# A change to a kernel

A Trainium2 kernel in raw Bass. Each change is traced through the code before it is run; then its result is given, and at the end why.

## The inputs

From the reference program:

~~~python
D_MODEL = 1024
BATCH = 1
SEQ = 256
DEPTH = 2
N_A_LAYERS = DEPTH // 2
N_B_LAYERS = DEPTH - N_A_LAYERS
RMS_EPS = 1e-6
GATED_NORM_EPS = 1e-5
SSM_EXPAND = 2
SSM_D_INNER = SSM_EXPAND * D_MODEL
SSM_HEAD_DIM = 64
SSM_N_HEADS = SSM_D_INNER // SSM_HEAD_DIM
SSM_N_GROUPS = 8
SSM_D_STATE = 128
SSM_CONV = 4
SSM_CHUNK = 128
SSM_CONV_DIM = SSM_D_INNER + 2 * SSM_N_GROUPS * SSM_D_STATE
SSM_IN_DIM = SSM_D_INNER + SSM_CONV_DIM + SSM_N_HEADS
ATT_PATTERNS = ((128, 1), (512, 4), (2048, 16))
ATT_N_GROUPS = len(ATT_PATTERNS)
ATT_HEAD_DIM = 128
ATT_HEADS_PER_GROUP = 8
ATT_KV_HEADS_PER_GROUP = 2
ATT_Q_DIM = ATT_N_GROUPS * ATT_HEADS_PER_GROUP * ATT_HEAD_DIM
ATT_KV_DIM = ATT_N_GROUPS * ATT_KV_HEADS_PER_GROUP * ATT_HEAD_DIM
ATT_OUT_DIM = ATT_HEADS_PER_GROUP * ATT_HEAD_DIM
ROPE_DIM = ATT_HEAD_DIM // 4
ROPE_THETA = 500000.0
FFN_DIM = 2816
FFN_CONV = 3
CHUNK = 64
RET_HEADS = 4
RET_QK_DIM = 256
RET_V_DIM = 512
RET_QK_W = RET_HEADS * RET_QK_DIM
def setup_inputs(seed=0):
    out = dict(first_inputs(seed))
    for name, value in second_inputs(seed + 1).items():
        if name != "x":
            out[name + "_2"] = value
    return out
def setup_inputs(seed=0):
    import zlib
    import numpy as np
    out = dict(_drawn_inputs(seed))
    spreads = {}
    factors = {'ssm_conv_b': 2.733,
     'ssm_d': 5.885,
     'ssm_norm': 3.941,
     'kv_norm': 8.0,
     'b_norm': 8.0,
     'ffn_norm': 3.376,
     'b_gate_2': 8.0,
     'ret_gn_g_2': 6.129,
     'conv_ln_g_2': 5.001,
     'conv_ln_b_2': 5.593,
     'b_conv_out_2': 3.33,
     'norm_xattn_g_2': 8.0,
     'norm_mem_g_2': 8.0,
     'norm_ffn_g_2': 2.776,
     'ffn_dw_b_2': 4.089,
     'norm_final_g_2': 2.842}
    for name, (base, spread) in spreads.items():
        noise = np.random.default_rng([zlib.crc32(name.encode()), seed]).standard_normal(out[name].shape)
        drawn = base * np.exp(spread * noise) if base else spread * noise
        out[name] = __import__('jax').numpy.asarray(drawn.astype(out[name].dtype))
    for name, factor in factors.items():
        out[name] = (out[name] * factor).astype(out[name].dtype)
    return out
~~~

## The kernel

This version passes the check below. Parts that the changes do not touch are left out, as marked.

~~~python
from contextlib import ExitStack, contextmanager
import numpy as np
import concourse.bass as bass
import concourse.mybir as mybir
F32 = mybir.dt.float32
F32R = mybir.dt.float32r
I32 = mybir.dt.int32
ACT = mybir.ActivationFunctionType
ALU = mybir.AluOpType
AX_X = mybir.AxisListType.X
P = 128
T = 256
TT = T // P
D = 1024
DC = D // P
SSM_IN = 2048
SSM_C = SSM_IN // P
HEADS_S, HEAD_S = 32, 64
# ... lines 19 to 26 left out
ROPE = 32
ROPE_PAIRS = ATT_G * (ATT_KV + ATT_H) // 2
RH, RQK, RV = 4, 256, 512
RCHUNK = 64
CTAPS = 31
XH, XHD = 4, 256
LAYERS2 = 2
NORM_PIECES = 4
NEG = -1.0e30
ROUND = 1.5 * 2.0 ** 23
TURN_PARTS = (6.28125, 2029.0 / 2 ** 20, float(np.float32(2 * np.pi - 6.28125 - 2029.0 / 2 ** 20)))
HALF_TURN = float(np.nextafter(np.float32(np.pi), np.float32(0)))
WIDE = 2048
NARROW = (FC // 2) * P
RAW = 5
HI = 3
# ... lines 43 to 49 stand in the diff
    s += [("up_a", "feat", DC, FC, 0), ("down", "pair", FC // 2, 16, DC)]
    s += [("att_k", "feat", DC, 3, 0), ("att_v", "tok", DC, 3, DC), ("att_q", "feat", DC, 12, 2 * DC)]
    s += [("att_o", "feat", DC, 4, 0)]
    s += [("up_a", "feat", DC, FC, 0), ("down", "pair", FC // 2, 16, DC)]
    for _ in range(LAYERS2):
        s += [("glu", "feat", DC, 8, MIXER_AT), ("ret_q", "feat", DC, 4, MIXER_AT), ("ret_k", "feat", DC, 4, MIXER_AT),
              ("ret_v", "tok_pair", DC // 2, 8, MIXER_AT), ("ret_g", "feat", DC, 8, MIXER_AT),
              ("gates", "feat", DC, 8, MIXER_AT), ("ret_out", "deep", 16, 8, RET_AT), ("mem_k", "feat", DC, 4, MEM_AT), ("conv_out", "feat", DC, 4, CONV_AT),
              ("mix", "feat", DC, 4, MIX_AT)]
        s += [("mem_q", "feat", DC, 4, XN_AT), ("mem_v", "tok_pair", DC // 2, 4, MEM_AT), ("mem_o", "feat", DC, 4, HEADS_AT)]
        s += [("up_b", "feat", DC, FC, 0), ("down", "pair", FC // 2, 16, DC)]
    return s
class Seg:
    def __init__(self, name, kind, nk, units, chunk0, base, at):
        self.name, self.kind, self.nk, self.units, self.chunk0 = name, kind, nk, units, chunk0
        self.base, self.at = base, at
        self.size = NARROW if kind == "pair" else WIDE
def plan():
    segs, base, rows = [], 0, {WIDE: 0, NARROW: 0}
    for name, kind, nk, units, chunk0 in segments():
        s = Seg(name, kind, nk, units, chunk0, base, 0)
# ... lines 71 to 78 left out
        n, first = 0, s.base + s.peel
# ... lines 80 to 100 left out
class Engine:
# ... lines 102 to 110 left out
    def passed(self, sem, n):
        self.seen[sem] = self.seen.get(sem, 0) + n
# ... lines 113 to 119 left out
        before = dict(self.seen)
# ... lines 121 to 128 left out
    def sweep(self, seg, body, steps=None):
        for u in range(seg.peel):
            body(u, u)
        first = seg.peel
# ... lines 133 to 139 left out
def build(nc, dram):
# ... lines 141 to 143 left out
    elsewhere = (base_of("att_o")[0] + 2,)
    col, ncol = column_names()
    with ExitStack() as ctx:
# ... lines 147 to 158 left out
        in_hi, in_lo = in_both[:, :, 0], in_both[:, :, 1]
# ... lines 160 to 170 left out
        ARENA = 14400
# ... lines 172 to 182 left out
        xn = view(ARENA - 2048, DC, T)
# ... lines 184 to 247 left out
        acc_free = sem("acc_free")
# ... lines 249 to 263 left out
        inh_ready = sem("inh_ready")
        in_ready = sem("in_ready")
# ... lines 266 to 342 left out
        def walk():
# ... lines 344 to 349 left out
            take.next = lambda: left[0]
            return take
        n = NORM_PIECES
        pieces = [("norm", n), ("groups", GROUPS_S), ("norm", n), ("hid", FC)]
        pieces += [("norms", 2 * n), ("heads", ATT_H), ("norm", n), ("hid", FC)]
        pieces += LAYERS2 * [("norm", n), ("ret", 8), ("memory", n), ("conv", 2), ("mix", 4), ("xheads", XH),
                             ("norm", n), ("hid", FC)]
        piece, made, count = {}, {}, {"all": 0, "vector": 0, "pool": 0}
        for name, n in pieces:
            maker = "pool" if name in ("groups", "hid", "ret", "mix") else "vector"
            piece.setdefault(name, []).append(count["all"])
            made.setdefault(name, []).append(count[maker])
            count["all"] += n
# ... lines 363 to 369 stand in the diff
        def weights(g):
            return w_hi[g % HI], w_lo[g % RAW]
        def banks_of(g):
            return [acc[g % 4][:, m * T:(m + 1) * T] for m in range(2)]
        def scaled_units(nth):
            return EARLY * (nth + 1 - (nth > 4) - (nth > 7))
        def unit_bank(seg, j):
            return acc[(seg.base + j) % (2 if seg.name == "att_q" else 4)]
        def slots(first, n):
            at = first % IN_CHUNKS
            return slice(at, at + n)
        def wide_banks(g):
            first = g - g % 2
# ... lines 383 to 389 left out
        def stages(*first_stack, second):
            for stage in first_stack:
                stage()
            for l in range(LAYERS2):
                for stage in second(l):
                    stage()
# ... lines 396 to 402 left out
        def _(sp):
# ... lines 404 to 421 left out
            def rows(g):
# ... lines 423 to 430 left out
                for half in range(2):
                    sp.dma_start(e_off[g % 3][half * HEAD_S:(half + 1) * HEAD_S].rearrange("p (c l) -> p c l", c=2),
                                 src[1:2].rearrange("a (c k l) -> a k c l", c=2, k=2)[:, half].broadcast_to([HEAD_S, 2, P])
# ... lines 434 to 455 left out
            for s in segs:
# ... lines 457 to 460 left out
                if s.name == "up_a" and layer == 0 and s.base < 50:
# ... lines 462 to 471 left out
        def _(pe):
# ... lines 473 to 475 left out
            def parts(name, nth, n, each, low, per=1, first=0):
                high, made_low = piece[name][nth] + first, made[name][nth] + first
                return [(range(each * p, each * (p + 1)), high + per * (p + 1), low, made_low + per * (p + 1)) for p in range(n)]
            def units(name, second_half=None, after=None, needs=None, bank=None, within=None, early=None, early_at=0, stats=None, wide_tail=False):
# ... lines 480 to 484 left out
                def body(u, j):
# ... lines 486 to 498 left out
                    elif seg.name in ("up_a", "up_b") and j >= TWO_FROM:
# ... lines 500 to 503 left out
                    if seg.name == "att_q" and j >= 2:
# ... lines 505 to 507 left out
                    def product(m, k, w, moving, start=False, stop=False):
                        first = early_at if early is not None and j < EARLY else seg.chunk0
# ... lines 510 to 516 left out
                    if seg.name in ("up_a", "up_b") and TWO_FROM <= j < TWO_TO:
                        banks = two_banks(seg, j)
                        def both_inputs(m, ks):
                            for k in ks:
                                ins = mm(banks[m][:], hi[:, k, m * P:(m + 1) * P], in_both[:, seg.chunk0 + k].rearrange("p a l -> p (a l)"),
# ... lines 522 to 525 left out
                        for m in range(2):
                            for k in range(nk):
                                mm(banks[m][:, 0:T], lo[:, k, m * P:(m + 1) * P], in_hi[:, seg.chunk0 + k, :], start=False, stop=False)
                        for m in range(2):
                            last = both_inputs(m, range(1, nk))
                    elif side_by_side(seg.name, j, seg.units):
                        begins, ends = not (pair and j % 2), not pair or j % 2 == 1
                        def both_parts(ks):
                            for k in ks:
                                first = seg.chunk0 - (22 if seg.name == "ssm_out" and k >= 14 else 0)
# ... lines 536 to 543 left out
                        for k in range(nk):
                            if pair and j % 2 and k == nk - 3:
                                pe.wait_ge(gin_ready, second_half)
                            last = product(0, k, lo, in_hi)
                        if ends:
                            last = both_parts(range(1 if begins else 0, nk))
                    elif early == -1 and j == 0:
                        for m in range(tiles):
                            for k in range(nk):
# ... lines 553 to 561 left out
                                product(m, k, hi, in_hi, start=k == 0)
                            for k in range(nk):
                                if m == 0:
                                    pe.wait_ge(early_lo, k + 1)
                                product(m, k, hi, in_lo)
                            for k in range(nk):
# ... lines 568 to 571 left out
                                last = product(m, k, lo, in_hi, stop=k == nk - 1)
                    elif early is not None and j < EARLY:
                        for m in range(tiles):
                            for k in range(nk):
                                if j == 0 and m == 0:
                                    pe.wait_ge(early_hi, DC * (early + 1) + k + 1)
                                product(m, k, hi, in_hi, start=k == 0)
                                product(m, k, lo, in_hi)
                            for k in range(nk):
                                if j == 0 and m == 0:
                                    pe.wait_ge(early_lo, DC * (early + 1) + k + 1)
                                last = product(m, k, hi, in_lo, stop=k == nk - 1)
# ... lines 584 to 588 left out
                            if j == EARLY - 1 and m == 0 and early == -1:
                                pe.wait_ge(ssm_in, 16 * 3)
                                pe.wait_ge(val_ready, NORM_PIECES)
                                dt_products(0)
                    elif needs and j == (0 if early is None else EARLY):
                        for m in range(tiles):
                            for chunks, high, _, _ in needs:
                                if m == 0:
                                    pe.wait_ge(inh_ready, high)
                                for k in chunks:
                                    product(m, k, hi, in_hi, start=k == 0)
                                    product(m, k, lo, in_hi)
                            for chunks, _, low_sem, low in needs:
                                if m == 0:
                                    pe.wait_ge(low_sem, low)
                                for k in chunks:
                                    last = product(m, k, hi, in_lo, stop=k == nk - 1)
                    else:
                        for m in range(tiles):
                            for k in range(nk):
                                if pair and j % 2 and k == nk - 3:
                                    pe.wait_ge(gin_ready, second_half)
                                product(m, k, hi, in_hi, start=k == 0 and not (halves and j % 2))
                                product(m, k, hi, in_lo)
                                last = product(m, k, lo, in_hi, stop=k == nk - 1 and not (halves and j % 2 == 0))
# ... lines 614 to 618 left out
                def groups(u, pieces):
# ... lines 620 to 625 left out
                    for ready, signal in ((0, 1), (2, 3)):
                        for piece_of in pieces:
                            pe.wait_ge(inh_ready if ready == 0 else piece_of[2], piece_of[signal])
                            for k in piece_of[0]:
                                c = seg.chunk0 + k - (22 if k >= 14 else 0)
                                out = acc[g % 4][:, 0:T]
                                if ready == 0:
                                    mm(out, hi[:, k, :], in_hi[:, c, :], start=k == 0, stop=False)
                                    mm(out, lo[:, k, :], in_hi[:, c, :], start=False, stop=False)
                                else:
                                    last = mm(out, hi[:, k, :], in_lo[:, c, :], start=False, stop=k == nk - 1)
# ... lines 637 to 639 left out
            def some_chunks(seg, u, ks, back, high, low, low_sem=in_ready):
# ... lines 641 to 644 left out
                    pe.wait_ge(acc_free, g - back)
                hi, lo = (w[:].rearrange("p (k n) -> p k n", k=DC) for w in weights(g))
                pe.wait_ge(inh_ready, high)
                pe.wait_ge(low_sem, low)
                for m in range(2):
                    out, at = acc[g % 4][:, m * T:(m + 1) * T], slice(m * P, (m + 1) * P)
                    for k in ks:
                        c = seg.chunk0 + k
                        mm(out, hi[:, k, at], in_hi[:, c, :], start=k == 0 and m == 0, stop=False)
                        mm(out, hi[:, k, at], in_lo[:, c, :], start=False, stop=False)
                        last = mm(out, lo[:, k, at], in_hi[:, c, :], start=False, stop=k == DC - 1 and m == 1)
                if ks[-1] == DC - 1:
                    last.then_inc(unit_done, 1)
# ... lines 658 to 664 stand in the diff
                E.wait(sum_ready, 1 + DC)
                mm(pA[:, 0:T], ones[:], ssum, start=True, stop=True).then_inc(ssum_ready, 1)
            def two_norm_stats():
                E.wait(sum_ready, 1 + DC)
                pe.wait_ge(twice_ready, 1)
                mm(pA[:, T:2 * T], ones[:], ssum2, start=True, stop=True)
                mm(pA[:, 0:T], ones[:], ssum, start=True, stop=True).then_inc(ssum_ready, 1)
            def ssd_first(g):
                pe.wait_ge(silu_ready, 2 * g + 2)
                if g:
                    pe.wait_ge(m_v, g)
                    pe.wait_ge(copy_a, g)
                for t in range(TT):
# ... lines 678 to 684 left out
            def ssd_second(g):
# ... lines 686 to 690 left out
                for t in range(TT):
                    for h in range(4):
                        c, half = h // 2, h % 2 * HEAD_S
                        last = mm(pC[half:half + HEAD_S, (2 * c + t) * P:(2 * c + t + 1) * P], xdt[:, t, h, :],
# ... lines 695 to 719 left out
            def dt_products(t):
                for k in range(DC):
                    last = mm(pB[:, t * HEADS_S:(t + 1) * HEADS_S], xn[:, k, t * P:(t + 1) * P], w_dt[:, k, :],
# ... lines 723 to 727 left out
            def mamba():
# ... lines 729 to 762 left out
                E.passed(in_ready, NORM_PIECES)
                project("xbc", after=first_half, needs=parts("norm", 0, NORM_PIECES, DC // NORM_PIECES, in_ready),
                        early=-1, early_at=DC)
                E.passed(silu_ready, 16)
                project("z", after=second_half, within=within_second)
                early_groups = parts("groups", 0, 4, 2, gin_ready)
                late_groups = parts("groups", 0, GROUPS_S, 2, gin_ready)[4:7] + [
                    (range(14, 16), piece["groups"][0] + GROUPS_S, group_low, 1)]
# ... lines 771 to 778 left out
                E.passed(gin_ready, GROUPS_S - 1)
                E.passed(y_ready, GROUPS_S)
# ... lines 781 to 784 left out
            def ffn(name, nth, early):
                def run():
                    E.passed(in_ready, NORM_PIECES)
                    project(name, needs=parts("norm", nth, NORM_PIECES, DC // NORM_PIECES, in_ready),
                            early=early, early_at=LATE_AT, stats=norm_stats, wide_tail=early > 0)
                    E.wait(gin_ready, FC // 2)
                    E.passed(gin_ready, FC // 2)
                    project("down", E.seen[gin_ready], after=memory_stats if early == 0 else None)
                return run
# ... lines 794 to 808 left out
            def att_turn(h):
                pe.wait_ge(pn_v, 2 * h + 2)
                if h:
                    pe.wait_ge(pt_a, 3 * h)
                    if h >= 2 or h % 2 == 0:
                        pe.wait_ge(in_ready, made["heads"][0] + (h if h == 7 else h - h % 2))
# ... lines 815 to 820 left out
            def att_out(h, beside):
                pe.wait_ge(pt_a, 3 * h + (4 if beside else 3))
                if h:
                    pe.wait_ge(in_ready, made["heads"][0] + h)
# ... lines 825 to 831 left out
            def attention():
                E.passed(in_ready, NORM_PIECES)
                project("att_k", early=1, stats=norm_stats)
                project("att_v", needs=parts("norms", 0, NORM_PIECES, DC // NORM_PIECES, in_ready))
                E.passed(in_ready, NORM_PIECES)
                def heads(u, j):
                    if j in turns_at:
                        att_turn(turns_at[j])
                    if j in scores_at:
                        att_scores(scores_at[j])
                    if j in outs_at:
                        att_out(outs_at[j], j in turns_at)
                project("att_q", after=heads, needs=parts("norms", 0, NORM_PIECES, DC // NORM_PIECES, in_ready, first=NORM_PIECES))
                seg, unit, _ = units("att_o")
                def some(u, ks):
                    some_chunks(seg, u, ks, 1, piece["heads"][0] + ks[-1] + 1, made["heads"][0] + ks[-1] + 1)
                some(0, (0, 1))
                att_scores(6)
                att_out(5, False)
                some(0, (2, 3))
                att_scores(7)
                some(0, (4,))
                att_turn(6)
                some(0, (5,))
                some(1, (0, 1))
                att_out(6, False)
                some(1, (2,))
                att_turn(7)
                some(1, (3,))
                some(0, (6,))
                att_out(7, False)
                some(1, (4, 5))
                some(0, (7,))
                some(1, (6, 7))
                E.passed(in_ready, ATT_H)
                for u in range(2, seg.units):
                    unit(u, u)
# ... lines 869 to 895 left out
            def mixer(l):
                def run():
                    E.passed(in_ready, NORM_PIECES)
                    project("glu", needs=parts("norm", 3 + 2 * l, NORM_PIECES, DC // NORM_PIECES, in_ready),
# ... lines 900 to 927 left out
                    E.wait(in_ready, NORM_PIECES)
                    project("mem_k")
                    E.wait(in_ready, 2)
                    project("conv_out")
                    E.passed(gin_ready, 4)
                    seg, unit, _ = units("mix")
                    def some(u, ks):
                        n = ks[-1] // 2 + 1
                        some_chunks(seg, u, ks, 3, piece["mix"][l] + n, made["mix"][l] + n, gin_ready)
# ... lines 937 to 961 left out
            def x_out(l, h):
# ... lines 963 to 966 left out
                if h >= 2:
                    pe.wait_ge(in_ready, made["xheads"][l] + h - 1)
# ... lines 969 to 974 left out
            def cross(l):
                def run():
# ... lines 977 to 992 left out
                    def some(u, ks):
                        some_chunks(seg, u, ks, 3, piece["xheads"][l] + ks[-1] // 2 + 1, made["xheads"][l] + ks[-1] // 2 + 1)
# ... lines 995 to 1001 left out
                    E.passed(in_ready, XH)
# ... lines 1003 to 1005 left out
            ffn_b = lambda l: ffn("up_b", 4 + 2 * l, 5 + 3 * l)
            stages(mamba, ffn("up_a", 1, 0), attention, ffn("up_a", 2, 2), second=lambda l: (mixer(l), cross(l), ffn_b(l)))
# ... lines 1008 to 1017 left out
        def _(dve):
# ... lines 1019 to 1022 left out
            def split(u, seg, j):
# ... lines 1024 to 1028 left out
                tt(w_lo[g % RAW][:, 0:n], raw[g % RAW][:, 0:n], w_hi[g % HI][:, 0:n], ALU.subtract).then_inc(lo_ready, 1)
# ... lines 1030 to 1088 left out
            def residual(name, nth=None, gain=None, at=0, twice=False, beside=None, final=False):
# ... lines 1090 to 1097 left out
                def early_parts(c, n):
                    for m in range(n):
                        ts(in_hi[:, bass.ds(c + (at + m), 1), :], x[:, bass.ds(c + m, 1), :], column(c, m), None, ALU.mult
                           ).then_inc(early_hi, 1)
                    for m in range(n):
                        dve.wait_ge(early_hi, c + (DC * (nth + 1) + m + 1))
                        stt(out=in_lo[:, bass.ds(c + (at + m), 1), :], in0=x[:, bass.ds(c + m, 1), :], scalar=column(c, m),
                            in1=in_hi[:, bass.ds(c + (at + m), 1), :], op0=ALU.mult, op1=ALU.subtract).then_inc(early_lo, 1)
# ... lines 1106 to 1176 left out
                E.passed(sum_ready, 1 + DC)
# ... lines 1178 to 1180 left out
            def residual_pairs(name, nth, gain, at):
# ... lines 1182 to 1191 left out
                def low(u):
                    for c in (2 * u, 2 * u + 1):
                        dve.wait_ge(early_hi, DC * (nth + 1) + c + 1)
                        stt(out=in_lo[:, at + c, :], in0=x[:, c, :], scalar=wcol(gain, c), in1=in_hi[:, at + c, :],
                            op0=ALU.mult, op1=ALU.subtract).then_inc(early_lo, 1)
# ... lines 1197 to 1216 left out
                for c in (6, 7):
                    ts(in_hi[:, at + c, :], x[:, c, :], wcol(gain, c), None, ALU.mult).then_inc(early_hi, 1)
# ... lines 1219 to 1221 left out
                E.passed(sum_ready, 1 + DC)
# ... lines 1223 to 1229 left out
                E.settle()
            def scaled(name, src, r, out, signal, chunks=range(DC)):
                for c in chunks:
                    column = two_gain[:, c:c + 1] if name is None else wcol(name, c)
                    ins = stt(out=out[:, c, :], in0=src[:, c, :], scalar=column, in1=r[:], op0=ALU.mult, op1=ALU.mult)
                    if c % (DC // NORM_PIECES) == DC // NORM_PIECES - 1:
                        ins.then_inc(signal, 1)
                    else:
                        E.mark(ins)
            def low_parts(src, chunk0, pieces, each, first=0):
                for n in range(first, pieces):
                    E.wait(inh_ready)
                    cs_ = slots(chunk0 + n * each, each)
# ... lines 1243 to 1257 stand in the diff
                banks = banks_of(u)
                for late in range(1, SSM_TAPS):
                    for m in range(2):
                        w = wcol("ssm_conv_w", chunks[m] * SSM_TAPS + SSM_TAPS - 1 - late)
                        if late > 1:
                            E.settle(1)
                        o = cv[u % 3][:, m, late:T]
                        ins = stt(out=o, in0=banks[m][:, 0:T - late], scalar=w, in1=o, op0=ALU.mult, op1=ALU.add)
                        E.mark(ins) if late < SSM_TAPS - 1 or m == 0 else ins.then_inc(acc_free, 1)
            def dt_first():
                dve.wait_ge(ssm_in, 16 * 3)
                dve.wait_ge(dt_mm, 1)
                tt(dt_raw, pB[:, 0:64].rearrange("p (t h) -> p t h", t=TT), dtb.unsqueeze(1).broadcast_to([P, TT, HEADS_S]),
                   ALU.add).then_inc(dt_v, 1)
            def dt_second():
# ... lines 1273 to 1278 left out
                E.mark(tt(dt_fix, dt_exp, dt_fix, ALU.subtract))
# ... lines 1280 to 1342 left out
            def mamba():
                nc.vector.memset(ones[:], 1.0).then_inc(ones_in, 1)
                dve.wait_ge(cols_in, 16)
                def first_split(half):
                    at = slice(half * WIDE // 2, (half + 1) * WIDE // 2)
                    if half == 0:
# ... lines 1349 to 1351 left out
                    tt(w_lo[0][:, at], raw[0][:, at], w_hi[0][:, at], ALU.subtract).then_inc(lo_ready if half else half_lo, 1)
                for i in range(DC // 2):
                    dve.wait_ge(x_in[i], 16)
                    for c in (2 * i, 2 * i + 1):
                        ts(in_hi[:, DC + c, :], x[:, c, :], wcol("a_norm", c), None, ALU.mult).then_inc(early_hi, 1)
                    for c in (2 * i, 2 * i + 1):
                        dve.wait_ge(early_hi, c + 1)
                        stt(out=in_lo[:, DC + c, :], in0=x[:, c, :], scalar=wcol("a_norm", c), in1=in_hi[:, DC + c, :],
                            op0=ALU.mult, op1=ALU.subtract).then_inc(early_lo, 1)
# ... lines 1361 to 1369 left out
                scaled("a_norm", x, rstd, xn, val_ready)
                scale_unit(xbc_seg, -1, 0)
                low_parts(xn, 0, NORM_PIECES // 2, DC // NORM_PIECES)
                scale_unit(xbc_seg, -1, 1)
                low_parts(xn, 0, NORM_PIECES, DC // NORM_PIECES, first=NORM_PIECES // 2)
# ... lines 1375 to 1413 left out
                E.passed(silu_ready, 16 + GROUPS_S)
# ... lines 1415 to 1443 left out
                dve.wait_ge(inh_ready, piece["groups"][0] + GROUPS_S)
                tt(in_lo[:, 0:2, :], xbc[:, 14:16, :], in_hi[:, 0:2, :], ALU.subtract).then_inc(group_low, 1)
                E.passed(inh_ready, GROUPS_S)
# ... lines 1447 to 1457 left out
            def ffn_a(layer):
                def run():
                    nth = 2 * layer
                    norm(f"ffn_norm{layer}", nth)
                    hid0 = made["hid"][layer]
                    conv, seg = f"ffn_conv{layer}", take("up_a")
# ... lines 1464 to 1478 left out
                    def halves_added(u):
                        banks, f, n = two_banks(seg, u), f_a[:, u % 2], (TWO_TO - TWO_FROM) * layer + u - TWO_FROM
# ... lines 1481 to 1484 left out
                    def later_taps(u):
                        n = (TWO_TO - TWO_FROM) * layer + u - TWO_FROM
# ... lines 1487 to 1496 left out
                    for u in range(TWO_FROM):
# ... lines 1498 to 1500 left out
                        if u in casts_ahead:
                            split(casts_ahead[u], seg, casts_ahead[u])
                    for u in range(TWO_FROM, TWO_TO):
# ... lines 1504 to 1506 left out
                    for u in range(TWO_TO, seg.units):
                        split(u + 2, seg, u + 2)
                        first(u)
                    E.passed(silu_ready, FC)
                    E.passed(inh_ready, FC)
# ... lines 1512 to 1519 left out
            def ffn_b(l):
                def run():
                    norm(f"f_norm{l}", 5 + 3 * l)
# ... lines 1523 to 1541 left out
                    def halves_added(u):
                        banks, f = two_banks(seg, u), f_b[:, u % 2]
                        for m in range(2):
                            dve.wait_ge(side_b, 2 * ((TWO_TO - TWO_FROM) * l + u - TWO_FROM) + m + 1)
                            ins = tt(f[:, m, :], f[:, m, :], banks[m][:, 0:T], ALU.add)
                            E.mark(ins) if m == 0 else ins.then_inc(acc_free, 1)
                    for u in range(TWO_FROM):
# ... lines 1549 to 1551 left out
                        if u in casts_ahead:
                            split(casts_ahead[u], seg, casts_ahead[u])
                        second(u)
                    split(TWO_FROM + 2, seg, TWO_FROM + 2)
                    for u in range(TWO_FROM, TWO_TO):
# ... lines 1557 to 1559 left out
                        E.passed(silu_ready, 1)
                        split(u + 3, seg, u + 3)
                    for u in range(TWO_TO, seg.units):
# ... lines 1563 to 1566 left out
                    E.passed(inh_ready, FC)
# ... lines 1568 to 1589 left out
            def att_low(h):
                dve.wait_ge(inh_ready, piece["heads"][0] + h + 1)
                tt(in_lo[:, h, :], turn_z[:, 0:T], in_hi[:, h, :], ALU.subtract).then_inc(in_ready, 1)
# ... lines 1593 to 1600 left out
            def attention():
                norm("kv_norm", 1, DC)
                project("att_k", nth=1)
                dve.wait_ge(tab_in, 16)
                def queries(u, j, banks):
                    if j == 0:
                        dve.wait_ge(in_ready, made["norms"][0] + NORM_PIECES)
                        scaled("b_norm", x, rstd, xn, val_ready)
                    if j == 1:
                        low_parts(xn, 2 * DC, NORM_PIECES, DC // NORM_PIECES)
# ... lines 1611 to 1613 left out
                project("att_v", None, queries)
                seg = take("att_q")
# ... lines 1616 to 1641 left out
                split(2, take.next(), 2)
                att_low(6)
                att_low(7)
                E.passed(inh_ready, ATT_H)
                nc.vector.tensor_copy(small[:, 8:9], tables[:, 640:641]).then_inc(tab_free, 1)
                residual_pairs("att_o", 2, "ffn_norm1", LATE_AT)
# ... lines 1648 to 1671 left out
            def rotary(u, j, banks):
# ... lines 1673 to 1681 left out
                E.mark(tt(qk[:, bass.ds(u, 1), o, :], rt[:, 0:1, :], rt[:, 3:4, :], ALU.subtract))
# ... lines 1683 to 1726 left out
            def mixer(l):
                def run():
                    norm(f"mix_norm{l}" if l else None, 3 + 3 * l, MIXER_AT)
# ... lines 1730 to 1770 left out
                    E.passed(inh_ready, 8)
                    def conv_end(u, j, banks):
# ... lines 1773 to 1787 left out
                        if j == 5:
                            low_parts(mem_t, MEM_AT, NORM_PIECES, DC // NORM_PIECES)
# ... lines 1790 to 1795 left out
                    def normed(u, j, banks):
                        if j in (1, 2):
                            low_parts(cvo[:, 4 * j - 4:], CONV_AT + 4 * j - 4, 1, 4)
# ... lines 1799 to 1811 left out
                    E.passed(inh_ready, 4)
# ... lines 1813 to 1831 left out
            def x_low(l, h):
                dve.wait_ge(inh_ready, piece["xheads"][l] + h + 1)
                at = HEADS_AT + 2 * h
                tt(in_lo[:, at:at + 2, :], (pD, pB)[h % 2][:].rearrange("p (c l) -> p c l", c=2), in_hi[:, at:at + 2, :], ALU.subtract
                   ).then_inc(in_ready, 1)
            def cross(l):
                def run():
# ... lines 1839 to 1861 left out
                    E.passed(inh_ready, XH)
# ... lines 1863 to 1872 left out
            stages(mamba, ffn_a(0), attention, ffn_a(1), second=lambda l: (mixer(l), cross(l), ffn_b(l)))
            finish()
        @block.scalar
        def _(act):
# ... lines 1877 to 1925 left out
            def high_parts(src, chunk0, pieces, each, ready=None):
                for n in range(pieces):
                    if ready is not None:
                        E.wait(ready)
                    copy(in_hi[:, slots(chunk0 + n * each, each), :], src[:, n * each:(n + 1) * each, :]
                         ).then_inc(inh_ready, 1)
            def norm(chunk0=0, roots=norm_root):
                seg = take.next()
# ... lines 1934 to 1936 left out
                high_parts(xn, chunk0, NORM_PIECES, DC // NORM_PIECES, val_ready)
# ... lines 1938 to 1942 left out
            def residual(name, nth, gain, at):
                seg = take(name)
                def high(u):
                    act.wait_ge(acc_free, seg.base + u + 1)
                    for c in (2 * u, 2 * u + 1):
                        fn(in_hi[:, at + c, :], x[:, c, :], ACT.Copy, scale=wcol(gain, c)).then_inc(early_hi, 1)
# ... lines 1949 to 2016 left out
            def group_high(g):
                act.wait_ge(scaled_v, g + 1)
                at = DC + 2 * g if g < 7 else 0
                copy(in_hi[:, at:at + 2, :], xbc[:, 2 * g:2 * g + 2, :]).then_inc(inh_ready, 1)
            def mamba():
# ... lines 2022 to 2035 left out
                high_parts(xn, 0, NORM_PIECES, DC // NORM_PIECES, val_ready)
# ... lines 2037 to 2054 left out
                def tap(u):
# ... lines 2056 to 2058 left out
                    if u == 2:
                        act.wait_ge(in_ready, NORM_PIECES)
# ... lines 2061 to 2142 left out
                E.passed(y_ready, GROUPS_S)
                act.wait_ge(rest_in, 32)
                project("ssm_out")
            def hidden(ready):
                def use(u, j, banks):
# ... lines 2148 to 2151 left out
                    copy(in_hi[:, bass.ds(u + DC, 1), :], f_h[:, r, :].unsqueeze(1)).then_inc(inh_ready, 1)
                return use
            def ffn_a(layer):
                def run():
                    norm()
                    seg, conv = take("up_a"), f"ffn_conv{layer}"
                    def silu(u):
                        E.wait(conv_ready)
                        fn(f_s[:, u % 2, :], f_g[:, u % 2, :], ACT.Silu).then_inc(silu_ready, 1)
                    def high(u):
                        E.wait(hid_ready)
                        copy(in_hi[:, u + DC, :], f_h[:, u % 2, :]).then_inc(inh_ready, 1)
                    def side(u):
                        act.wait_ge(unit_done, seg.base + u + 1)
                        for m in range(2):
                            copy(f_a[:, u % 2, m, :], two_banks(seg, u)[m][:, T:2 * T]).then_inc(side_f, 1)
                    def last_taps(u):
                        n = (TWO_TO - TWO_FROM) * layer + u - TWO_FROM
                        act.wait_ge(gate_sum, n + 1)
# ... lines 2171 to 2178 stand in the diff
                            high(u)
                    split(TWO_FROM + 2, seg, TWO_FROM + 2)
                    for u in range(TWO_FROM, TWO_TO):
                        side(u)
                        last_taps(u)
                        silu(u - 1)
                        split(u + 3, seg, u + 3)
                        high(u - 1)
                    silu(TWO_TO - 1)
                    high(TWO_TO - 1)
                    for u in range(TWO_TO, seg.units):
                        if u < seg.units - 1:
                            split(u + 3, seg, u + 3)
# ... lines 2192 to 2202 left out
            def ffn_b(l):
                def run():
                    norm()
                    seg = take("up_b")
                    def silu(u):
                        E.wait(conv_ready)
                        fn(f_s[:, u % 2, :], f_g[:, u % 2, :], ACT.Silu).then_inc(silu_ready, 1)
                    def high(u):
                        copy(in_hi[:, u + DC, :], f_h[:, u % 2, :]).then_inc(inh_ready, 1)
                    def used(u):
                        silu(u)
                        act.wait_ge(acc_free, seg.base + u + 1)
                        high(u)
                    def side(u):
# ... lines 2217 to 2226 stand in the diff
                    for u in range(TWO_FROM, TWO_TO):
                        side(u)
                        split(u + 3, seg, u + 3)
                        if u > TWO_FROM:
                            E.wait(hid_ready)
                        else:
                            act.wait_ge(acc_free, seg.base + u)
                        high(u - 1)
                        silu(u)
                    E.wait(hid_ready)
                    high(TWO_TO - 1)
                    for u in range(TWO_TO, seg.units):
                        if u < seg.units - 1:
# ... lines 2240 to 2257 left out
            def att_high(h):
                act.wait_ge(o_mm, h + 1)
                copy(in_hi[:, h, :], turn_z[:, 0:T]).then_inc(inh_ready, 1)
# ... lines 2261 to 2271 left out
            def attention():
                norm(DC)
                project("att_k", lambda u, j, banks: rope_out(u, acc[(segs[5].base + u) % 4], 1.0), nth=1)
                v_copy = copy_out(tokens_of(v_tok))
                def values(u, j, banks):
                    v_copy(u, j, banks)
                    if j == 1:
                        high_parts(xn, 2 * DC, NORM_PIECES, DC // NORM_PIECES, val_ready)
                project("att_v", values, steps={a_order: 1})
                seg = take("att_q")
# ... lines 2282 to 2302 left out
                split(2, take.next(), 2)
# ... lines 2304 to 2318 left out
                residual("att_o", 2, "ffn_norm1", LATE_AT)
# ... lines 2320 to 2366 left out
            def ret_high(l, u):
                act.wait_ge(gated_v, 8 * l + u + 1)
                copy(in_hi[:, 2 * u + RET_AT:2 * u + RET_AT + 2, :], ret_y[:, 2 * u:2 * u + 2, :]).then_inc(inh_ready, 1)
            def mixer(l):
                def run():
                    norm(MIXER_AT, norm_root if l else two_roots)
# ... lines 2373 to 2398 left out
                    def conv_stats(u, j, banks):
# ... lines 2400 to 2402 left out
                        if j == 3:
                            high_parts(mem_t, MEM_AT, NORM_PIECES, DC // NORM_PIECES, val_ready)
# ... lines 2405 to 2412 left out
                    def conv_branch(u, j, banks):
# ... lines 2414 to 2417 left out
                        E.wait(lnn_v, NORM_PIECES // 2)
# ... lines 2419 to 2423 left out
                    def mixed(u, j, banks):
                        E.wait(val_ready)
                        copy(in_hi[:, bass.ds(u * 2 + MIX_AT, 2), :], gate[:, bass.ds(u * 2 + DC, 2), :]).then_inc(inh_ready, 1)
# ... lines 2427 to 2441 left out
            def x_high(l, h):
                act.wait_ge(xo_mm, XH * l + h + 1)
                at = HEADS_AT + 2 * h
                copy(in_hi[:, at:at + 2, :], (pD, pB)[h % 2][:].rearrange("p (c l) -> p c l", c=2)).then_inc(inh_ready, 1)
# ... lines 2446 to 2479 left out
            stages(mamba, ffn_a(0), attention, ffn_a(1), second=lambda l: (mixer(l), cross(l), ffn_b(l)))
# ... lines 2481 to 2484 left out
        def _(pool):
            E = Engine(pool, p_order)
            take = walk()
            tt, ts, stt = nc.gpsimd.tensor_tensor, nc.gpsimd.tensor_scalar, nc.gpsimd.scalar_tensor_tensor
            def skip(*names):
                for n in names:
                    take(n)
            def low_parts(name, first_piece, dst, src, before=None):
                seg = take(name)
                def body(u, j):
                    if before:
                        before(u, j)
                    pool.wait_ge(inh_ready, u + (first_piece + 1))
# ... lines 2498 to 2503 stand in the diff
                    pool.wait_ge(silu_ready, u + (gates + 1))
                    if TWO_FROM <= u < TWO_TO:
                        pool.wait_ge(val_taps, (TWO_TO - TWO_FROM) * n + u - TWO_FROM + 1)
                    else:
                        pool.wait_ge(acc_free, u + (seg_base + 1))
                    pool.wait_ge(gin_ready, u + (made["hid"][n] - 1))
                    tt(f_h[:, j % 2, :], f_s[:, j % 2, :], f_v[:, j % 2, :], ALU.mult).then_inc(hid_ready, 1)
                def multiply_sum(u, j):
                    if not TWO_FROM <= u < TWO_TO:
                        return
                    pool.wait_ge(silu_ready, 16 + GROUPS_S + n * FC + 8 * (n - 1) + u + 1)
                    pool.wait_ge(acc_free, u + (seg.base + 1))
                    pool.wait_ge(gin_ready, u + (made["hid"][n] - 1))
                    tt(f_h[:, j % 2, :], f_s[:, j % 2, :], f_b[:, j % 2, 0, :], ALU.mult).then_inc(hid_ready, 1)
# ... lines 2518 to 2523 stand in the diff
                seg = None
# ... lines 2525 to 2530 stand in the diff
                    low_parts("conv_out", piece["mix"][l], lambda u: bass.ds(u * 2 + MIX_AT, 2),
                              lambda u, j: gate[:, bass.ds(u * 2 + DC, 2), :])
                    skip("mix")
                return run
            def ssd_mask(g):
                pool.wait_ge(rows_in[g % 2], 32 * (g // 2 + 1))
                seg = seg_m[g % 2].rearrange("p t h l -> p (t h) l")
                tt(seg, seg, tri_mask.unsqueeze(1).broadcast_to([P, TT * 4, P]), ALU.add).then_inc(seg_v, 1)
            def mamba():
                for g in range(GROUPS_S):
                    ssd_mask(g)
                for g in range(GROUPS_S - 1):
                    pool.wait_ge(inh_ready, piece["groups"][0] + g + 1)
                    d = slice(DC + 2 * g, DC + 2 * g + 2)
                    tt(in_lo[:, d, :], xbc[:, 2 * g:2 * g + 2, :], in_hi[:, d, :], ALU.subtract).then_inc(gin_ready, 1)
                skip("xbc", "z", "ssm_out")
            stages(mamba, ffn("up_a", 0), lambda: skip("att_k", "att_v", "att_q", "att_o"),
                   ffn("up_a", 1), second=lambda l: (mixer(l), lambda: skip("mem_q", "mem_v", "mem_o"),
                                                     ffn("up_b", 2 + l)))
def tiles(w, order=None):
    k, n = w.shape
    v = w.reshape(k // P, P, n // P, P)
    if order is not None:
        v = v[:, :, order]
    nk, per = (8, 2) if k == D else ((16, 1) if k == 16 * P else (FC // 2, 1))
    if k == FFN:
        v = v.reshape(2, nk, P, n // P, P).transpose(3, 0, 2, 1, 4)
        return v.reshape(-1, P, nk * P)
    v = v.reshape(nk, P, n // P // per, per, P).transpose(2, 1, 0, 3, 4)
    return v.reshape(-1, P, nk * per * P)
def wide_tiles(w):
    k, n = w.shape
# ... lines 2563 to 2566 left out
def constants():
# ... lines 2568 to 2572 left out
    half = ROPE // 2
# ... lines 2574 to 2579 left out
    for first, sign in ((0, f(-1)), (ROPE, f(1))):
        t1[first:first + half, 0:T] = np.cos(ang)
        t1[first:first + half, T:2 * T] = sign * np.sin(ang)
# ... lines 2583 to 2599 left out
def arrays(v):
# ... lines 2601 to 2610 left out
    half = ROPE // 2
    dims = np.concatenate([np.arange(half), np.arange(ROPE, ROPE + half), np.arange(half, ROPE), np.arange(ROPE + half, HD)])
# ... lines 2613 to 2664 left out
~~~

## The check

Each version is built for the chip and then run in the instruction-level simulator with its race detector on. The run must end, and the outputs must be finite and agree with the reference within bounds. A version can fail by a data race, a semaphore race, a deadlock, NaN or inf, wrong values, a read of memory that it has not written, or a refusal by the build. The simulator fills memory that was never written with NaN and refuses most reads of bytes that still belong to an earlier tile. The race detector takes semaphore waits and drains, with what follows from them, as order. Queue order serves between TensorE's matmuls and transposes, except in the row-tile case below; on another engine it does not order a compute instruction's write after an earlier compute instruction's read, whatever the distance. It also counts as data races, when nothing orders them, two engines on one PSUM bank and 32-partition quadrant, reads included; two matmuls from different row tiles of one tiling mode into one bank and quadrant; and two Pool instructions in which different Q7 cores both read or both write the same 16 partitions, the cores being counted from each operand's start partition. A wait on an engine's compute instruction covers its earlier compute instructions. Most reads of SBUF or PSUM bytes last written under another tensor's name are refused, padding included.

## Change 1, to the kernel above

~~~diff
--- before.py
+++ after.py
@@ -43,7 +43,7 @@
 IN_CHUNKS = DC + FC
 CONV_AT, MIX_AT, MEM_AT, XN_AT, HEADS_AT, RET_AT, MIXER_AT, LATE_AT = 0, DC, 22, 0, DC, 6, 22, 22
 EARLY = 3
-TWO_FROM, TWO_TO = 8, 19
+TWO_FROM, TWO_TO = 6, 21
 WARM = 20, 8, 2, 5
 def segments():
     s = [("xbc", "feat", DC, 16, 0), ("z", "feat", DC, 8, 0), ("ssm_out", "deep", SSM_C, 8, DC)]
@@ -363,7 +363,7 @@
             count[maker] += n - (name == "groups")
         def side_by_side(name, j, units):
             return name == "down" and j < units - 2 or name == "ssm_out" and 2 <= j < units - 1 or name == "ret_out"
-        casts_ahead = {0: 4, 1: 5, 2: 6, 4: 7, 5: 8, 7: 9}
+        casts_ahead = {0: 4, 1: 5, 2: 6, 4: 7}
         def two_banks(seg, u):
             pair = (seg.base + TWO_FROM - 1) % 4 // 2 ^ 1 ^ (u - TWO_FROM) % 2
             return acc[2 * pair], acc[2 * pair + 1]
@@ -658,7 +658,7 @@
             def project(name, second_half=None, after=None, needs=None, **early):
                 seg, body, _ = units(name, second_half, after, needs, **early)
                 if seg.kind == "pair":
-                    pe.wait_ge(acc_free, seg.base - 2)
+                    pe.wait_ge(acc_free, seg.base - 1)
                 E.sweep(seg, body)
                 return seg
             def norm_stats():
@@ -1243,15 +1243,14 @@
                     tt(in_lo[:, cs_, :], src[:, n * each:(n + 1) * each, :], in_hi[:, cs_, :], ALU.subtract
                        ).then_inc(in_ready, 1)
             def norm(name, nth, chunk0=0):
-                seg, half = take.next(), NORM_PIECES // 2
+                seg = take.next()
                 split(2, seg, 2)
                 reciprocal_std(rstd[:])
                 scaled(name, x, rstd, xn, val_ready)
                 scale_unit(seg, nth, 0)
-                low_parts(xn, chunk0, half, DC // NORM_PIECES)
                 scale_unit(seg, nth, 1)
                 split(3, seg, 3)
-                low_parts(xn, chunk0, NORM_PIECES, DC // NORM_PIECES, first=half)
+                E.passed(inh_ready, NORM_PIECES)
             def conv4(u):
                 chunks = conv_chunks(u)
                 dve.wait_ge(tap_a, u + 1)
@@ -2171,8 +2170,8 @@
                         fn(f_g[:, u % 2, :], f_a[:, u % 2, 0], ACT.Copy, scale=wcol(conv, u * FFN_TAPS + 2)).then_inc(tap_f, 1)
                         act.wait_ge(acc_free, seg.base + u + 1)
                         fn(f_v[:, u % 2, :], f_a[:, u % 2, 1], ACT.Copy, scale=wcol(conv, u * FFN_TAPS + (FC * FFN_TAPS + 2))).then_inc(tap_f, 1)
-                    done = (0, 1, 2, 3, 4, 5, 7)
-                    for n in range(6):
+                    done = (0, 1, 2, 3, 5)
+                    for n in range(4):
                         split(n + 4, seg, n + 4)
                         for u in range(done[n], done[n + 1]):
                             silu(u)
@@ -2217,10 +2216,10 @@
                         act.wait_ge(unit_done, seg.base + u + 1)
                         for m in range(2):
                             copy(f_b[:, u % 2, m, :], two_banks(seg, u)[m][:, T:2 * T]).then_inc(side_b, 1)
-                    done = (0, 1, 2, 4, 5, 7)
-                    for n in range(6):
+                    done = (0, 1, 2, 4, 5)
+                    for n in range(4):
                         split(n + 4, seg, n + 4)
-                        for u in range(done[n], done[n + 1] if n < 5 else done[n]):
+                        for u in range(done[n], done[n + 1]):
                             used(u)
                     silu(TWO_FROM - 1)
                     split(TWO_FROM + 2, seg, TWO_FROM + 2)
@@ -2498,6 +2497,12 @@
                     d = dst(u)
                     tt(in_lo[:, d, :], src(u, j), in_hi[:, d, :], ALU.subtract).then_inc(gin_ready, 1)
                 E.sweep(seg, body)
+            def norm_low_parts(nth, chunk0):
+                each = DC // NORM_PIECES
+                for n in range(NORM_PIECES):
+                    pool.wait_ge(inh_ready, piece["norm"][nth] + n + 1)
+                    d = slots(chunk0 + n * each, each)
+                    tt(in_lo[:, d, :], xn[:, n * each:(n + 1) * each, :], in_hi[:, d, :], ALU.subtract).then_inc(in_ready, 1)
             def ffn(name, n):
                 def multiply(u, j):
                     seg_base, gates = seg.base, 16 + GROUPS_S + n * FC
@@ -2518,6 +2523,7 @@
                 def run():
                     nonlocal seg
                     seg = take.next()
+                    norm_low_parts(n + 1 if name == "up_a" else 2 * n, 0)
                     low_parts(name, piece["hid"][n], lambda u: bass.ds(u + DC, 1), lambda u, j: f_h[:, j % 2].unsqueeze(1),
                               multiply if name == "up_a" else multiply_sum)
                     skip("down")
@@ -2525,6 +2531,7 @@
                 return run
             def mixer(l):
                 def run():
+                    norm_low_parts(3 + 2 * l, MIXER_AT)
                     skip("glu", "ret_q", "ret_k", "ret_v")
                     low_parts("ret_g", piece["ret"][l], lambda u: bass.ds(u * 2 + RET_AT, 2), lambda u, j: ret_y[:, bass.ds(u * 2, 2), :])
                     skip("gates", "ret_out", "mem_k")
~~~

### Trace

1. Hunks in order.
(a) `TWO_FROM, TWO_TO = 6, 21` instead of 8, 19. It touches the two-bank units of `up_a` and `up_b`, and every count built from these names.
(b) `casts_ahead` loses 5:8 and 7:9, so it lists casts 4 to 7.
(c) PE `project`: the pair wait on `acc_free` goes from `seg.base - 2` to `seg.base - 1`.
(d) DVE `norm`: both `low_parts` calls go, with their `in_lo` writes, `inh_ready` waits and `in_ready` increments. `E.passed(inh_ready, NORM_PIECES)` is added.
(e), (f) ACT `done` lists of `ffn_a` and `ffn_b`, with fewer trips.
(g) Pool: new `norm_low_parts`, which waits on `inh_ready`, writes `in_lo` from `xn` and `in_hi`, and increments `in_ready`.
(h), (i) Calls of it in Pool `ffn` and Pool `mixer`.

2. Bases for hunks (a) and (c). From `segments()`: 16+8+8 gives `up_a` base 32, `down` 54, `att_k` 70, `att_v` 73, `att_q` 76, `att_o` 88, second `up_a` 92, `down` 114. Each second layer takes 110 units from 130, so `up_b` is at 202 and 312, `down` at 224 and 334.
Banks at base 32: unit 5 has g=37, and 37 % 4 // 2 = 0, so unit 6 takes pair 1 (acc 2, 3), last used by units 2 and 3. Unit 7 takes pair 0 (units 4, 5). Unit 13 is seven steps on, so pair 0. Unit 20 is fourteen on, so pair 1. Unit 21 has g=53, acc 1, last used by unit 19 in pair 0.
Both range lengths, 11 and 15, are one less than a multiple of 4, so the last wide pair stays opposite the first single unit after it. The PE wait for `j >= TWO_FROM` is among the lines left out, so its number is not judged.

3. Does `down` start on a bank still being read? Assuming it takes acc 2 and 3 at g=54, these were last used by unit 20, index 52, and the new wait is 53, which covers index 52. Formerly unit 19 (index 51) was last there, and 52 covered it. The arithmetic of (c) agrees with (a).

4. Casts, hunks (b), (e), (f). ACT in `ffn_a`: `split(n + 4)` for n 0..3 gives 4, 5, 6, 7; `split(TWO_FROM + 2)` gives 8; `split(u + 3)` for u 6..20 gives 9..23; the tail loop has u=21, and `u < seg.units - 1` is false. Every index 4..23 appears once.
Silu: `done = (0, 1, 2, 3, 5)` gives units 0; 1; 2; 3, 4. Then `silu(u - 1)` at u=6 gives 5 and at u=20 gives 19, `silu(TWO_TO - 1)` gives 20, and unit 21 is left to the tail.
In `ffn_b`, `(0, 1, 2, 4, 5)` gives 0; 1; 2, 3; 4, then `silu(5)`, and the loop does 6..20. The DVE of `ffn_b` does 4..7 from `casts_ahead`, then `split(8)`, then 9..23. In DVE `ffn_a` the tail `split(u + 2)` gives 23 at u=21; the middle loop's split is left out.

5. Could the cast order lock up? ACT casts 7 into `w_hi[g % HI]`, the slot of unit 4. PE unit 4 needs the low part of cast 4, which the DVE makes at u=0, and a bank used by unit 0. The DVE makes cast 7 at u=4, ahead of PE unit 7. Cast 8 reuses unit 5's slot, and unit 5 needs cast 5, made at u=1. No cycle in what is printed.

6. Pool operands of (g): `in_lo`, `xn` and `in_hi` are read and written by DVE and ACT under the same names, and `xn` is a `view` of the arena. Reads and writes use the same partitions, so each Q7 core handles its own rows. The Trainium skill's page on the GPSIMD engine says the engine cannot reach PSUM; these tensors are split by Pool elsewhere, and `xn` is fed to matmuls as a moving or stationary operand, which TensorE reads from SBUF. Legal as printed.

7. Which `piece["norm"]` entry does each call wait on? The list fills as 0 mamba, 1 first `up_a`, 2 second `up_a`, then 3, 4 for layer 0 and 5, 6 for layer 1. Calls: `n + 1` gives 1 and 2; `2 * n` with n = 2 + l gives 4 and 6; `3 + 2 * l` gives 3 and 5. These fit the PE's `nth` values. Mamba keeps its own `low_parts(xn, 0, ...)` on the DVE.

8. Every caller of DVE `norm` must now have a Pool partner. The printed callers are `ffn_a`, `ffn_b`, `mixer`, and `attention`, with `norm("kv_norm", 1, DC)`. Who makes the low parts of the attention norm? Its pieces are under the name `norms`, not `norm`. Pool's stage for attention is the unchanged `lambda: skip("att_k", "att_v", "att_q", "att_o")`. It calls nothing but `skip`, whose body is `take(n)`. So the four `in_ready` increments and the `in_lo` writes at chunks DC to 2*DC-1 have been taken from the DVE and given to nobody.

9. Counts. Vector pieces before `norms`: mamba's norm 4 and the first FFN norm 4; `groups` and `hid` are pool pieces. So `made["norms"][0]` = 8. `in_ready` stands at 4 after mamba and at 8 after Pool's `norm_low_parts(1, 0)`.
PE `att_k` has 3 units, all below `EARLY`, and uses `early_hi` and `early_lo`, so it can pass. Then `project("att_v", needs=parts("norms", 0, ...))`: at j=0 the branch `needs and j == (0 if early is None else EARLY)` runs `pe.wait_ge(low_sem, low)` with `low_sem` = `in_ready` and low = 8 + 1 = 9. The value stays 8.

10. Can another increment reach 9? DVE's next `low_parts(xn, 2 * DC, ...)` comes in `queries` at j=1, after `dve.wait_ge(in_ready, made["norms"][0] + NORM_PIECES)`, which is 12, at j=0. `att_low` follows `att_v` in DVE order. Pool goes on to `ffn("up_a", 1)` and waits for `inh_ready` at `piece["norm"][2] + 1`, beyond the `norms` and `heads` pieces. ACT gives the first four `norms` pieces in `norm(DC)`, but the `heads` pieces need attention results, so Pool stops as well. Lines 1611 to 1613, at the end of `queries`, are left out, but they come after the wait for 12 at j=0.

11. Does something fail earlier? `in_ready` now has DVE and Pool as incrementers. Pool's first new wait is on `inh_ready`, which ACT raises after `val_ready` from DVE, issued after mamba's low parts, so the groups of increments are ordered. Whether an arena buffer written during early `up_a` units overlaps `xn` under Pool's read cannot be seen, the views being left out; that is only possible.

12. Weighing: the bank shift and cast lists close on the printed lines. The attention norm has lost its low parts, so PE waits for `in_ready` 9, DVE for 12 and Pool for a later `inh_ready`, on every schedule. A possible `xn` race ranks below it. The forecast is a deadlock at the first unit of `att_v`.

Verdict before the run: it deadlocks (chance of passing: 3 in 100).

### Result

The version deadlocked.

~~~text
DeadlockException: Deadlock detected!
simulate(): machine quiescent with 58 timeline(s) still parked — deadlock:
  core 0 I-17660: parked on SemWait { wait: SyncWait { sync_type: semaphore, id: 134, ant_name: Some("in_ready"), wait_mode: sem_ge_imm, wait_value: Some(12), wait_reg: None }, receive_overhead_ns: 7 }
  core 0 I-22320: parked on SemWait { wait: SyncWait { sync_type: semaphore, id: 107, ant_name: Some("unit_done"), wait_mode: sem_ge_imm, wait_value: Some(74), wait_reg: None }, receive_overhead_ns: 8 }
[cut]
~~~

## Trying a fix

Steps 8 to 10 found it: the printed wait for `in_ready` 12 is the DVE's at j=0 in `queries`, and `unit_done` 74 is `att_v` unit 0 at base 73. Pool must supply the four `norms` pieces, since the change moves norm low parts there.

~~~diff
--- before.py
+++ after.py
@@ -2498,8 +2498,8 @@
                     tt(in_lo[:, d, :], src(u, j), in_hi[:, d, :], ALU.subtract).then_inc(gin_ready, 1)
                 E.sweep(seg, body)
-            def norm_low_parts(nth, chunk0):
+            def norm_low_parts(nth, chunk0, name="norm"):
                 each = DC // NORM_PIECES
                 for n in range(NORM_PIECES):
-                    pool.wait_ge(inh_ready, piece["norm"][nth] + n + 1)
+                    pool.wait_ge(inh_ready, piece[name][nth] + n + 1)
                     d = slots(chunk0 + n * each, each)
                     tt(in_lo[:, d, :], xn[:, n * each:(n + 1) * each, :], in_hi[:, d, :], ALU.subtract).then_inc(in_ready, 1)
@@ -2552,5 +2552,5 @@
                     tt(in_lo[:, d, :], xbc[:, 2 * g:2 * g + 2, :], in_hi[:, d, :], ALU.subtract).then_inc(gin_ready, 1)
                 skip("xbc", "z", "ssm_out")
-            stages(mamba, ffn("up_a", 0), lambda: skip("att_k", "att_v", "att_q", "att_o"),
+            stages(mamba, ffn("up_a", 0), lambda: (norm_low_parts(0, DC, "norms"), skip("att_k", "att_v", "att_q", "att_o")),
                    ffn("up_a", 1), second=lambda l: (mixer(l), lambda: skip("mem_q", "mem_v", "mem_o"),
                                                      ffn("up_b", 2 + l)))
~~~

Pool now raises `in_ready` from 8 to 12 on the first four `norms` pieces, so PE gets 9 to 12 and the DVE's wait for 12 also holds back its `b_norm` overwrite of `xn` until Pool has read it. The later four pieces stay with the DVE, so no count doubles. The remaining risk is a race that the deadlock hid in the mixers or `up_b`, where left-out views may overlap `xn`; it is the smaller weight. Chance of passing: 77 in 100.

The patched version passed the check.

The pass confirms that Pool's call for the `norms` pieces is enough. It is a cure: the call makes the missing `in_lo` writes and increments, and the change keeps all its parts. The low halves could instead have stayed with the DVE for this norm, at the cost of that part of the change. The bank and cast hunks were not run alone, and the patched version was not run on a chip.

## Why change 1 failed

The rule is from the code: a `wait_ge` needs the increments that it counts to exist, whichever engine makes them. Before the change, the DVE's `norm` made the low halves and their increments itself, so every caller, `attention` included, got both with the call. On a chip the same waits would never be met (not run); the Trainium skill's page on hangs lists unsatisfiable semaphore waits as a cause.

The trace in hindsight. The forecast was right. Step 8 decided it, by pairing each printed caller of DVE `norm` with Pool, and steps 9 and 10 gave the counts. Step 6 overstates one ground: the printed Pool splits elsewhere use `in_hi` and `in_lo`, but none reads `xn`; its conclusion that the operands are legal stands. Step 2 did not judge the left-out bank wait, step 3 assumed that `down` takes acc 2 and 3, and step 11 left a possible `xn` race open because the views are left out. The patched version keeps the shifted range, the `acc_free` wait of `seg.base - 1` and Pool's reads of `xn`, so under this check those doubts raised no fault.

To carry over. When a shared helper's work and semaphore increments move to another engine, list every caller of that helper and find, for each, which engine now does the work and makes the increments, then count the semaphore at the first wait after a caller for which none does.
